# A change to a kernel

A Trainium2 kernel in Tile. Each change is traced through the code before it is run; then its result is given, and at the end why.

## The inputs

From the reference program:

~~~python
D_MODEL = 1024
BATCH = 1
SEQ = 256
DEPTH = 2
DN_HEADS = 4
DN_HEAD_DIM = 128
DN_WIDTH = DN_HEADS * DN_HEAD_DIM
DN_CONV = 4
DN_CHUNK = 64
SWA_HEADS = 8
SWA_HEAD_DIM = 64
SWA_WIDTH = SWA_HEADS * SWA_HEAD_DIM
DILATED_CONFIGS = ((128, 1), (512, 4), (2048, 16))
ATTN_BLOCK = 128
ROPE_THETA = 500000.0
ROPE_DIM = SWA_HEAD_DIM // 4
D_MIX = DN_WIDTH + SWA_WIDTH
IN_SPLITS = (3 * DN_WIDTH, DN_WIDTH, DN_HEADS, DN_HEADS, SWA_WIDTH, SWA_WIDTH, SWA_WIDTH)
IN_WIDTH = sum(IN_SPLITS)
D_FF = 2816
FFN_CONV = 3
NORM_EPS = 1e-6
DEPTH_2 = 1
HEAD_DIM = D_MODEL // 16
GLA_HEADS = 4
GLA_DK = HEAD_DIM // 2
GLA_DV = HEAD_DIM
GLA_GATE_RANK = 16
GLA_GATE_TAU = 16.0
GLA_CHUNK = 64
CONV_CH = 4 * HEAD_DIM
CONV_GROUPS = 4
CONV_WIDTH = 31
DIFF_HEADS = 4
DIFF_D = HEAD_DIM
Q_BLOCK = 128
D_MIX_2 = GLA_HEADS * GLA_DV + CONV_CH + DIFF_HEADS * 2 * DIFF_D
N_IN = sum(IN_SPLITS_2)
N_GROUPS = 4
EXPERTS_PER_GROUP = 4
N_EXPERTS = N_GROUPS * EXPERTS_PER_GROUP
TOP_K = 2
def setup_inputs(seed=0):
    out = dict(first_inputs(seed))
    for name, value in second_inputs(seed + 1).items():
        if name != "x":
            out[name + "_2"] = value
    return out
def setup_inputs(seed=0):
    import zlib
    import numpy as np
    out = dict(_drawn_inputs(seed))
    spreads = {}
    factors = {'post_ffn_norm': 2.752,
     'mix_norm_g_2': 5.645,
     'gla_gate_b_2': 8.0,
     'gla_norm_g_2': 42.7,
     'conv_b_2': 29.059,
     'conv_norm_g_2': 200.0,
     'conv_norm_b_2': 200.0,
     'diff_qnorm_g_2': 8.0,
     'diff_knorm_g_2': 8.0,
     'diff_lq2_2': 8.0,
     'diff_lk2_2': 8.0,
     'diff_subln_g_2': 153.756,
     'ffn_norm_g_2': 16.119,
     'router_group_b_2': 109.532,
     'router_expert_b_2': 135.128}
    for name, (base, spread) in spreads.items():
        noise = np.random.default_rng([zlib.crc32(name.encode()), seed]).standard_normal(out[name].shape)
        drawn = base * np.exp(spread * noise) if base else spread * noise
        out[name] = __import__('jax').numpy.asarray(drawn.astype(out[name].dtype))
    for name, factor in factors.items():
        out[name] = (out[name] * factor).astype(out[name].dtype)
    return out
~~~

## The kernel

This version passes the check below. Parts that the changes do not touch are left out, as marked.

~~~python
import math
from contextlib import ExitStack
import numpy as np
import concourse.bass as bass
import concourse.tile as tile
from concourse import mybir
from concourse._compat import with_exitstack
F32 = mybir.dt.float32
F32R = mybir.dt.float32r
I32 = mybir.dt.int32
AF = mybir.ActivationFunctionType
OP = mybir.AluOpType
AX = mybir.AxisListType
P = 128
S = 256
NT = 2
D = 1024
KT = 8
L1 = 2
FT = 22
START = 3
GENG = (1, 1)
# ... lines 23 to 26 left out
LATEF = 4
ORDERF = (4, 5, 6, 7, 8, 0, 1, 9, 10, 11, 2, 3, *range(12, 22))
DEPTH = 4
EARLY = 0
WR = 5
WH = 5
RING = 7
MORE = (None,) * 5 + ("grow", "hres")
AFTER = 4
KPOOL = ()
GAT = 1
XPOOL = 0
CUT0 = ((0, 512),)
CUT1 = ((512, 768), (768, 1024))
YUP = True
RSQ = (1.0, -0.5, 0.37499722695340487, -0.3125009091063101, 0.27502146815610246, -0.24676164253236588)
PIECES = 4
LAG = True
LAGW = 1
LAGN = 3
EVAC = (0, 1, 2, 3, 4, 5, 6, 7)
LAGB = None
LAGT = 0
LAGK = 7
LAGE = 2
POOLED0 = 0
FIRST = 1
BK0 = (4, 5)
BK1 = (4, 5)
RSW = 1
PS1 = (2, 0, 3, 1)
PSF = (2, 0, 3, 1)
WARM = 8
ORDER2 = "L0D1QG"
OUT2 = (4, 5, 6, 7, 2, 3, 0, 1)
POOLED = 5
POOL1 = 0
POOL2 = 0
POOLF = 0
NEG = -3.0e38
EPS = 1e-6
LAM_INIT = 0.8 - 0.6 * math.exp(-0.3 * 0)
C_ID, C_LE, C_GT = 0, 128, 256
C_DB, C_DC, C_CB = 384, 768, 1152
C_COS, C_SIN = 1536, 1552
C_IDX = 1568
C_IO = C_IDX + 8
C_GM = C_IO + 128
C_N = C_GM + 7 * 128
M_T, M_G = 0, 7 * 64
M_N = 7 * 64 + 7 * 128
A_PM, A_PF, A_DC, A_DO, A_FC, A_FB, A_N = 0, 8, 16, 64, 65, 197, 241
B_MN, B_FN, B_CW, B_CB, B_CG, B_CBB, B_GN, B_DQ, B_DK, B_SL, B_N = 0, 8, 16, 78, 80, 82, 84, 85, 86, 87, 88
def _constants():
# ... lines 81 to 86 left out
    for col, (i, j) in ((0, (p, f)), (128, (p + 128, np.arange(256)[None, :]))):
        n = j.shape[1]
        dist = i - j
        mult = np.where(dist >= 0, (dist <= 128) * 1.0 + (dist % 4 == 0) + (dist % 16 == 0), 0.0)
        c[:, C_DB + col:C_DB + col + n] = np.where(mult > 0, 0.0, NEG)
        c[:, C_DC + col:C_DC + col + n] = mult
        c[:, C_CB + col:C_CB + col + n] = np.where(dist >= 0, 0.0, NEG)
    pos = np.arange(S, dtype=np.float32)
    inv = np.float32(500000.0) ** (-np.arange(0, 16, 2, dtype=np.float32) / np.float32(16))
    ang = (pos[:, None] * inv[None, :]).astype(np.float32)
    for t in range(NT):
        c[:, C_COS + 8 * t:C_COS + 8 * t + 8] = np.cos(ang[t * 128:(t + 1) * 128])
# ... lines 99 to 115 left out
    def cols(a):
        return a.reshape(-1, 128).T
    def chan(w, c0):
        return w.reshape(KT, 128, -1)[:, :, c0:c0 + 128].transpose(1, 0, 2).reshape(128, 1024)
    def tok(w):
        return w.reshape(4, 2, 128, 512).transpose(0, 2, 1, 3).reshape(4, 128, 1024)
    def narrow(w):
        return w.reshape(KT, 128, -1).transpose(1, 0, 2).reshape(128, -1)
# ... lines 124 to 156 left out
    rw = np.concatenate([f["router_group_w_2"][0], f["router_expert_w_2"][0]], axis=1)
# ... lines 158 to 178 left out
SM_ALOG, SM_DT, SM_RB, SM_LQ, SM_LK, SM_N = 0, 8, 16, 36, 164, 292
class Weave:
    def __init__(self):
        self.now = 0.0
        self.chains = []
    def add(self, gen):
        self.chains.append([gen, 0.0, None])
    def run(self, filler):
        while True:
# ... lines 188 to 206 left out
            if moved:
                continue
            if filler is not None:
                try:
                    r = next(filler)
                except StopIteration:
                    filler = None
                    continue
                if r is not None:
                    self.now += r
                    continue
            t = [c[1] for c in self.chains if c[2] is None or c[2]()]
            if not t:
                assert filler is None and not self.chains, "the chains wait for each other"
                return
            self.now = max(self.now, min(t))
@with_exitstack
def emit(ctx, tc, A, out, stop=None, dbg=None):
    nc = tc.nc
    V, SC, G, T = nc.vector, nc.scalar, nc.gpsimd, nc.tensor
    H = 4
    cp = ctx.enter_context(tc.tile_pool(name="cp", bufs=1))
    wp = ctx.enter_context(tc.tile_pool(name="wp", bufs=5))
    psp = ctx.enter_context(tc.tile_pool(name="psp", bufs=1, space=bass.MemoryType.PSUM))
    xp = ctx.enter_context(tc.tile_pool(name="xp", bufs=1))
    cm = ctx.enter_context(tc.tile_pool(name="cm", bufs=3))
    pools = {"cm": cm, "xp": xp}
    common = {"half", "rsq_a", "rsq_b", "rs1", "ss", "ssum", "dg", "grow", "hres", "rv", "rows"}
    lasting = {"xh", "xl", "mh", "ml"}
    cnt = [0]
    def nm(s):
        cnt[0] += 1
        return f"{s}_{cnt[0]}"
    def bank(i):
        return psp.tile([P, 512], F32, name=nm(f"b{i}"), tag=f"b{i}")
    def tmp(shape, dt=F32, tag="t", bufs=None):
        return pools["cm" if tag in common else "xp" if tag in lasting else "tp"].tile(shape, dt, name=nm(tag), tag=tag, bufs=bufs)
    share = [0, 0]
    marks = []
    gate = []
    heads = []
    def phase(n=0):
        share[:] = n, 0
        st = ExitStack()
        pools["tp"] = st.enter_context(tc.tile_pool(name=nm("tp"), bufs=3))
        return st
    def tap(name, ap):
        if dbg and name in dbg:
            nc.sync.dma_start(dbg[name], ap)
    cst = cp.tile([P, C_GM], F32, name="cst")
    nc.scalar.dma_start(cst[:, :C_LE], A["cst"][:, :C_LE])
    gain0 = cp.tile([P, 8], F32, name="gain0")
    nc.scalar.dma_start(gain0, A["par"][0, :, A_PM:A_PM + 8])
    x = cp.tile([P, NT, D], F32, name="x")
    for c in (slice(0, D // 2), slice(D // 2, D)):
        nc.sync.dma_start(x[:, 0, c], A["x"][0, :, c])
    par = cp.tile([P, L1, A_N], F32, name="par")
    msk = cp.tile([P, M_N], mybir.dt.int8, name="msk")
    par2 = cp.tile([P, B_N], F32, name="par2")
    small = cp.tile([P, SM_N], F32, name="small")
    ones = cp.tile([P, 128], F32, name="ones")
    G.memset(ones, 1.0)
    ones1 = ones[:, 0:1]
    SC.activation(tmp([P, 1], tag="ssum"), ones1, AF.Square)
    warm = bank(7)
    for _ in range(WARM):
        T.matmul(warm[:, 0:128], ones, ones, start=True, stop=True)
    ident = cst[:, C_ID:C_ID + 128]
    le = cst[:, C_LE:C_LE + 128]
    gt = cst[:, C_GT:C_GT + 128]
    gtr = cp.tile([P, 128], F32R, name="gtr")
    def late_loads():
        nc.sync.dma_start(cst[:, C_LE:], A["cst"][:, C_LE:C_GM])
        SC.copy(gtr, gt)
        nc.sync.dma_start(par, A["par"].rearrange("l p n -> p l n"))
        nc.sync.dma_start(small, A["small"].to_broadcast([P, SM_N]))
        nc.sync.dma_start(par2, A["par2"])
        for c0, c1 in ((0, 672), (672, M_N)):
            mf = tmp([P, 672], tag="at", bufs=2)
            nc.sync.dma_start(mf[:, :c1 - c0], A["msk"][:, c0:c1])
            G.tensor_copy(msk[:, c0:c1], mf[:, :c1 - c0])
    def tr(o, i):
        T.transpose(o, i, ident[:i.shape[0], :i.shape[0]])
    def rsqrt(o, v):
        shp = list(v.shape)
        b = tmp(shp, tag="rsq_b")
        a = tmp(shp, tag="rsq_a")
        V.tensor_scalar(o.bitcast(I32), v.bitcast(I32), -0.5, 1597463007.0, op0=OP.mult, op1=OP.add)
        for _ in range(3):
            V.tensor_tensor(a, o, o, op=OP.mult)
            V.scalar_tensor_tensor(b, a, -0.5, v, op0=OP.mult, op1=OP.mult)
            V.scalar_tensor_tensor(o, b, 1.5, o, op0=OP.add, op1=OP.mult)
    def rsqrt1(ss, scale, o=None):
        c = tmp([P, 5], tag="rs1")
        u, y, q, e, v = (c[:, i:i + 1] for i in range(5))
        V.tensor_scalar(u, ss[:, 0:1], ss[:, 1:2], EPS / scale, op0=OP.add, op1=OP.add)
        V.tensor_scalar(y.bitcast(I32), u.bitcast(I32), -0.5, 1597463007.0, op0=OP.mult, op1=OP.add)
        V.tensor_scalar(q, y, y, None, op0=OP.mult)
        V.tensor_scalar(e, q, u, 1.0, op0=OP.mult, op1=OP.subtract)
        V.tensor_scalar(v, e, RSQ[5], RSQ[4], op0=OP.mult, op1=OP.add)
        for i in (3, 2, 1, 0):
            V.tensor_scalar(v, v, e, RSQ[i], op0=OP.mult, op1=OP.add)
        r = v if o is None else o
        V.tensor_scalar(r, v, y, scale ** -0.5, op0=OP.mult, op1=OP.mult)
        return r
    def low(l, src, h, eng):
        n = PIECES if eng is G else 1
        w = src.shape[-1] // n
        for i in range(n):
            c = slice(i * w, (i + 1) * w)
            eng.tensor_tensor(l[..., c], src[..., c], h[..., c].bitcast(F32), op=OP.subtract)
    def split(h, l, src, gain=None, eng=V):
        if gain is None:
            SC.copy(h, src)
            low(l, src, h, eng)
        else:
            i = SC.activation(h, src, AF.Identity, scale=gain)
            j = V.scalar_tensor_tensor(l, src, gain, h.bitcast(F32), op0=OP.mult, op1=OP.subtract)
            return i.ins, j.ins
    more = []
    def raw_tile():
        if more:
            more.append(more.pop(0))
            if more[-1]:
                return tmp([P, 1024], tag=more[-1], bufs=1)
        return wp.tile([P, 1024], F32, name=nm("wr"), tag="wr", bufs=WR)
    def weight(ap, eng=None, first=False, raw=None, to=None):
        if eng is None:
            share[1] += 1
            eng = G if share[0] and share[1] % share[0] == 0 else V
        if raw is None:
            raw = raw_tile()
            nc.sync.dma_start(raw, ap)
        h, l = to or (wp.tile([P, 1024], F32R, name=nm("wh"), tag="wh", bufs=WH),
                      wp.tile([P, 1024], F32R, name=nm("wl"), tag="wl", bufs=WH))
        last = gate.pop() if gate else None
        with tc.issue_after(last) if last else ExitStack():
            heads[:] = [(V.tensor_copy if first else SC.copy)(h, raw).ins]
        low(l, raw, h, eng)
        return h, l
    def narrow_w(ap, n):
        raw = tmp([P, KT, n], tag="nr", bufs=1)
        nc.sync.dma_start(raw, ap.rearrange("p (k c) -> p k c", k=KT))
        hl = tmp([P, KT, 2, n], F32R, tag="nh", bufs=1)
        split(hl[:, :, 0], hl[:, :, 1], raw)
        return hl.rearrange("p k j c -> p k (j c)")
    def narrow_gen(p, w, xT):
        xh, xl = xT
        n = w.shape[2]
        for k in range(KT):
            T.matmul(p[:n, :S], w[:, k, :], xh[:, k, :], start=k == 0, stop=False)
            T.matmul(p[:n // 2, :S], w[:, k, :n // 2], xl[:, k, :], start=False, stop=k == KT - 1)
            if k % 4 == 3:
                yield 0.9
    def mm3(o, ah, al, bh, bl, start, stop):
        T.matmul(o, ah, bh, start=start, stop=False)
        T.matmul(o, ah, bl, start=False, stop=False)
        T.matmul(o, al, bh, start=False, stop=stop)
    def xT_tiles(tag="x"):
        return (tmp([P, KT, S], F32R, tag=tag + "h", bufs=1), tmp([P, KT, S], F32R, tag=tag + "l", bufs=1))
    def square_sum(src, n):
        ss = tmp([P, 2], tag="ss")
        for i in range(2):
            junk = tmp([P, 512], tag="half")
            SC.activation(junk, src(i), AF.Square, accum_out=ss[:, i:i + 1])
        return ss
    def rows_in(t, xT, a, g, gain, done):
        xh, xl = xT
        yield lambda: ("out", t) in done and (t == 0 or g is not None or ("w", START) in done)
        after = tc.issue_after(heads[0]) if t and g is None else ExitStack()
        if g is not None:
            residual(t, a, g)
            yield (0, 4.5)
        ps = [bank(b) for b in ((BK0, BK1)[t] if g is not None else (4, 5, 6, 3))]
        nb = len(ps)
        at = [(k // (KT // nb), k % (KT // nb)) if (ALT0 if g is None else ALT1) else (k % nb, k // nb) for k in range(KT)]
        at = [ps[b][:, c * 128:(c + 1) * 128] for b, c in at]
        for k in range(KT):
            tr(at[k], x[:, t, k * 128:(k + 1) * 128])
        ins = []
        with after:
            for k in EVAC if g is not None else range(KT):
                ins.append(split(xh[:, k, t * 128:(t + 1) * 128], xl[:, k, t * 128:(t + 1) * 128],
                                 at[k], gain[:, k:k + 1]))
        marks[t:] = [ins]
        if g is not None and LAGW is not None and t == 0:
            gate[:] = [ins[LAGW][0]] + [None] * LAGN
        yield (0.86, 2.2)
        done.add(("x", t))
    def row_scales(nv, done, lag):
        rv, hv, R = nv
        for t in range(NT):
            yield lambda: ("x", max(t, RSW)) in done
            with ExitStack() as st:
                for i in ([marks[t if LAGT is None else LAGT][LAGK]] if lag is None else [marks[1][-1]] if lag else []):
                    for j in i[:LAGE]:
                        st.enter_context(tc.issue_after(j))
                r = rsqrt1(square_sum(lambda i: x[:, t, i * 512:(i + 1) * 512], 2), 1.0 / D, rv[:, t:t + 1])
            G.tensor_scalar(hv[:, t:t + 1], r, 0.5, None, op0=OP.mult)
            dg = tmp([P, 128], tag="dg")
            G.tensor_scalar(dg, ident, r, None, op0=OP.mult)
            yield (0, 6)
            p = bank(4 + t)
            T.matmul(p[:, 0:128], ones, dg, start=True, stop=True)
            SC.copy(R[:, t * 128:(t + 1) * 128], p[:, 0:128])
            yield (0.2, 3.1)
            done.add(("r", t))
    def boundary(xT, nv, a, row_ap, gain, done, lag=0):
        g = post_norm_rows(row_ap) if row_ap is not None else None
        return [rows_in(t, xT, a, g, gain, done) for t in range(NT)] + [row_scales(nv, done, lag)]
    def norm_values():
        return tmp([P, NT], tag="rv", bufs=2), tmp([P, NT], tag="rv", bufs=2), tmp([P, S], tag="rows", bufs=1)
    def wait(done, key):
        while key not in done:
            yield None
    def post_norm_rows(row_ap):
        g = tmp([P, 2, 512], tag="grow", bufs=1)
        for n in range(2):
            nc.sync.dma_start(g[:, n], row_ap[:, n * 512:(n + 1) * 512].to_broadcast([P, 512]))
        return [g[:, n] for n in range(2)]
    def residual(t, a, g):
        ss = square_sum(lambda n: a[t][n], 2)
        for n in range(2):
            V.tensor_tensor(a[t][n], a[t][n], g[n], op=OP.mult)
        r = rsqrt1(ss, 1.0 / D)
        for n in range(2):
            ns = slice(n * 512, (n + 1) * 512)
            V.scalar_tensor_tensor(x[:, t, ns], a[t][n], r, x[:, t, ns], op0=OP.mult, op1=OP.add)
    def chan_gen(p, w, xT):
        wh, wl = (a.rearrange("p (k c) -> p k c", k=KT) for a in w)
        xh, xl = xT
        n = wh.shape[2]
        for k in range(KT):
            mm3(p[:n, :S], wh[:, k, :], wl[:, k, :], xh[:, k, :], xl[:, k, :], k == 0, k == KT - 1)
            if k % 2:
                yield 0.66
    def tok_gen(a, chunks, xT):
        xh, xl = xT
        for kk in range(4):
            wh, wl = (v.rearrange("p (k c) -> p k c", k=2) for v in weight(chunks[kk]))
            for k2 in range(2):
                k = kk * 2 + k2
                for t in range(NT):
                    sl = slice(t * 128, (t + 1) * 128)
                    mm3(a[t], xh[:, k, sl], xl[:, k, sl], wh[:, k2, :], wl[:, k2, :], k == 0, k == KT - 1)
                    yield 0.65
    def tok_first(ps, chunks, xT, done, end, mid=None, ahead=None):
        xh, xl = xT
        ws = {}
        def part(j, kk, t):
            if (j, kk) not in ws:
                ws[j, kk] = [v.rearrange("p (k c) -> p k c", k=2) for v in (
                    ahead.pop(0) if ahead else weight(chunks[j][kk], G if len(ws) < (POOLED0 if mid else POOLED) else None, mid and len(ws) < FIRST))]
                if mid:
                    done.add(("w", len(ws)))
            wh, wl = ws[j, kk]
            for k2 in range(2):
                k = kk * 2 + k2
                sl = slice(t * 128, (t + 1) * 128)
                mm3(ps[j][t], xh[:, k, sl], xl[:, k, sl], wh[:, k2, :], wl[:, k2, :], k == 0, k == KT - 1)
# ... lines 467 to 487 left out
    def out_gen(a, chunks, mT, order, ready, held, late_k):
        xh, xl = mT
        def part(k, t, w):
            wh, wl = w
            sl = slice(t * 128, (t + 1) * 128)
            for n in range(2):
                ns = slice(n * 512, (n + 1) * 512)
                mm3(a[t][n], xh[:, k, sl], xl[:, k, sl], wh[:, ns], wl[:, ns], k == order[0], k == order[-1])
        for i, k in enumerate(order):
# ... lines 497 to 504 left out
            else:
                held.append(lambda k=k, w=w: part(k, 1, w))
    def turn(last, o, w, m, **kw):
        with tc.issue_after(last) if last is not None else ExitStack():
            return T.matmul(o, w, m, **kw).ins
    def scores(ps, qks):
        last = None
        for c0, c1, q0 in ((0, 128, 0), (128, 384, 128)):
            for p, (qT, kT) in zip(ps, qks):
                last = turn(last, p[:, c0:c1], qT[:, q0:q0 + 128], kT[:, 0:c1 - c0], start=True, stop=True)
    def probs(p, bias, n):
        sm = tmp([P, 384], tag="sm", bufs=n)
        mx = tmp([P, 2], tag="mx")
        V.tensor_tensor_reduce(sm[:, 0:128], p[:, 0:128], bias[:, 0:128], 1.0, NEG, op0=OP.add, op1=OP.max,
                               accum_out=mx[:, 0:1])
        V.tensor_tensor_reduce(sm[:, 128:384], p[:, 128:384], bias[:, 128:384], 1.0, NEG, op0=OP.add, op1=OP.max,
                               accum_out=mx[:, 1:2])
        nmx = tmp([P, 2], tag="nmx")
        V.tensor_scalar(nmx, mx, -0.125, None, op0=OP.mult)
        return sm, nmx
    QT = ((0, 128), (128, 384))
    def transpose_probs(b, sm):
        p = bank(b)
        for c in range(3):
            tr(p[:, c * 128:(c + 1) * 128], sm[:, c * 128:(c + 1) * 128])
        o = tmp([P, 384], tag="pT", bufs=3)
        SC.copy(o, p[:, :384])
        return o
    def mix_values(os, pTs, vs):
        last = None
        for c, i, p0, start, stop in ((0, 0, 0, True, True), (128, 0, 128, True, False), (128, 1, 256, False, True)):
            for o, pT, v in zip(os, pTs, vs):
                last = turn(last, o[:, c:c + 128], v[i], pT[:, p0:p0 + 128], start=start, stop=stop)
    def silu_half(o, h, tag, n):
        th = tmp([P, n], tag=tag)
        SC.activation(th, h, AF.Tanh)
        V.scalar_tensor_tensor(o, th, 1.0, h, op0=OP.add, op1=OP.mult)
    def silu_tok(a, n, o, hr):
        h = tmp([P, n], tag="half")
        SC.activation(h, a, AF.Identity, scale=hr)
        th = tmp([P, n], tag="half")
        SC.activation(th, h, AF.Tanh)
        V.scalar_tensor_tensor(o, th, 1.0, h, op0=OP.add, op1=OP.mult)
    def head_norm(o, nh, w, c=None, post=None):
        head_norms([o], nh, w, c, post)
# ... lines 550 to 567 left out
    def finish(held, done):
        for f in held:
            f()
            yield 1.3
        if held:
            done.add(("out", 1))
        held.clear()
    def mixer1(l, before, held, a0):
        pl = par[:, l]
        w = A["win"][l]
        done = {("out", 0)}
        env = {}
        def second_rows():
            nc.sync.dma_start(x[:, 1, :], A["x"][1])
            done.add(("out", 1))
# ... lines 583 to 597 left out
            def nb():
                fb[0] += 1
                return bank(fb[0] % 3)
            yield from finish(held, done)
            ps = [[bank(PS1[0]), bank(PS1[1])], [bank(PS1[2]), bank(PS1[3])]]
            def end(gi):
                for t in range(NT):
                    SC.activation(toks[gi][t], ps[gi][t], AF.Identity, scale=rv[:, t:t + 1])
                done.add("qk"[gi])
# ... lines 607 to 646 left out
        def conv(p, j, dst):
            q = tmp([P, S], tag="cr", bufs=2)
            V.tensor_tensor(q, p[:, :S], R, op=OP.mult)
            y = tmp([P, S], tag="cy")
            SC.activation(y, q, AF.Identity, scale=half[:, 4 * j + 3:4 * j + 4])
            for d in (1, 2, 3):
                V.scalar_tensor_tensor(y[:, d:], q[:, :S - d], half[:, 4 * j + 3 - d:4 * j + 4 - d], y[:, d:],
                                       op0=OP.mult, op1=OP.add)
            silu_half(dst, y, "cth", S)
# ... lines 656 to 704 left out
        def delta(gi):
            hs = (2 * gi, 2 * gi + 1)
            hsl = slice(2 * gi, 2 * gi + 2)
            A_, B_ = 3 + gi, 5
# ... lines 709 to 723 left out
            TT = tmp([P, NT, 2, 128], tag="TT", bufs=2)
            RR = tmp([P, NT, 2, 128], tag="RR", bufs=2)
# ... lines 726 to 776 left out
            def step_p(lv):
                s = 1 << lv
                pq = bank(A_)
                tv = TTu.rearrange("p u (b j s) -> p u b j s", j=2, s=s)
                for u in range(4):
                    T.matmul(pq[:, u * 64:(u + 1) * 64], atu[:, u, 0, :], tv[:, u, :, 0, :], start=True, stop=True)
                pn = tmp([P, 4, 64], tag="pn")
                SC.activation(pn, pq[:, :256].rearrange("p (h s) -> p h s", h=4), AF.Copy, scale=-1.0)
                return pq, tv, pn
            def step_r():
                rp = bank(B_)
                for u in range(4):
                    tr(rp[:, u * 128:(u + 1) * 128], TTu[:, u, :])
                V.tensor_copy(RRu, rp.rearrange("p (h s) -> p h s", h=4))
# ... lines 791 to 834 left out
            def two(p, c0, pairs):
                for hh in range(2):
                    for n, (x_, y_) in enumerate(pairs):
                        T.matmul(p[:, c0 + hh * 128:c0 + (hh + 1) * 128], x_(hh), y_(hh), start=n == 0,
                                 stop=n == len(pairs) - 1)
                return p[:, c0:c0 + 256].rearrange("p (h s) -> p h s", h=2)
# ... lines 841 to 953 left out
        done = {("out", 0)}
# ... lines 955 to 960 left out
        def down(i, ah, al, w, ts):
            wh, wl = w
            for t in ts:
                sl = slice(t * 128, (t + 1) * 128)
                for n in range(2):
                    ns = slice(n * 512, (n + 1) * 512)
                    mm3(a[t][n], ah[:, sl], al[:, sl], wh[:, ns], wl[:, ns], i == order[0], i == order[-1])
        def down_any(i, ah, al):
            if i == order[0]:
                a[0][:] = [bank(0), bank(1)]
                a[1][:] = [bank(6), bank(7)]
            w = weight(A["down"][l, i])
            if i < FT - LATEF:
                down(i, ah, al, w, (0, 1))
            else:
                down(i, ah, al, w, (0,))
                late.append(lambda: down(i, ah, al, w, (1,)))
        def conv(j, p, rows=None):
            if rows is not None:
                q = tmp([P, S], tag="fq", bufs=4)
                V.tensor_tensor(q, p, rows, op=OP.mult)
                p = q
            u = tmp([P, S], tag="fu", bufs=4)
            cw = pl[:, A_FC + 3 * j:A_FC + 3 * j + 3]
            SC.activation(u, p, AF.Identity, scale=cw[:, 2:3], bias=pl[:, A_FB + j:A_FB + j + 1])
            for d in (1, 2):
                V.scalar_tensor_tensor(u[:, d:], p[:, :S - d], cw[:, 2 - d:3 - d], u[:, d:], op0=OP.mult, op1=OP.add)
            return u
        def act(i, us):
            SC.activation(us[0], us[0], AF.Gelu_apprx_tanh)
            V.tensor_tensor(us[0], us[0], us[1], op=OP.mult)
            n = order.index(i) % KT
            ah, al = sh[:, n, :], sl_[:, n, :]
            split(ah, al, us[0])
            return ah, al
# ... lines 996 to 999 left out
            def end(gi):
                for t in range(NT):
                    rows[gi][t] = tmp([P, 512], tag=f"fr{gi}", bufs=2)
                    SC.activation(rows[gi][t], ps[gi][t], AF.Identity, scale=rv[:, t:t + 1])
# ... lines 1004 to 1032 left out
    def mixer2(before, held, a0):
        w = A["win2"]
        done = {("out", 0)}
# ... lines 1036 to 1070 left out
        def nb():
            fb[0] += 1
            return bank(fb[0] % 3)
        def gate_part():
            p = nb()
            yield from narrow_gen(p, glw, xT)
            V.tensor_tensor(lr[:32], p[:32, :S], R[:32], op=OP.mult)
            done.add("lr")
        def gla_part():
            p = bank(0)
            yield from chan_gen(p, weight(w[0]), xT)
            V.scalar_tensor_tensor(gqT, p[:, :S], 32.0 ** -0.5, R, op0=OP.mult, op1=OP.mult)
            p = bank(1)
            yield from chan_gen(p, weight(w[1]), xT)
            V.tensor_tensor(gkT, p[:, :S], R, op=OP.mult)
            done.add("gk")
        def conv_part(ct):
            pa = nb()
            yield from chan_gen(pa, weight(w[2 + 2 * ct]), xT)
            pg = nb()
            yield from chan_gen(pg, weight(w[3 + 2 * ct]), xT)
            th = tmp([P, S], tag="cth")
            V.tensor_tensor(th, pg[:, :S], R, op=OP.mult)
            SC.activation(th, th, AF.Tanh, scale=0.5)
            V.scalar_tensor_tensor(th, th, 1.0, pa[:, :S], op0=OP.add, op1=OP.mult)
            V.tensor_tensor(zp[:, ct, 30:], th, R, op=OP.mult)
            done.add(("zp", ct))
        def diff_part():
            p = [nb(), nb()]
            yield from tok_gen(p, w[18:22], xT)
            for t in range(NT):
                SC.activation(toks[2][t], p[t], AF.Identity, scale=rv[:, t:t + 1])
            done.add("v")
        def value_part():
            p = [bank(0), bank(1)]
            yield from tok_gen(p, w[6:10], xT)
            for t in range(NT):
                SC.activation(gv[t], p[t][:, 0:256], AF.Identity, scale=rv[:, t:t + 1])
                silu_tok(p[t][:, 256:512], 256, gog[t], hv[:, t:t + 1])
            done.add("gv")
# ... lines 1111 to 1115 left out
            def end(gi):
                for t in range(NT):
                    SC.activation(toks[gi][t], ps[gi][t], AF.Identity, scale=rv[:, t:t + 1])
                done.add("qk"[gi])
# ... lines 1120 to 1127 left out
        def conv(ct):
            yield lambda: ("zp", ct) in done
            yield (0, 0.8)
            y = yc[:, ct, :]
            SC.activation(y, zp[:, ct, 0:S], AF.Identity, scale=cwh[:, 31 * ct:31 * ct + 1], bias=par2[:, B_CB + ct:B_CB + ct + 1])
            for j in range(1, 31):
                V.scalar_tensor_tensor(y, zp[:, ct, j:j + S], cwh[:, 31 * ct + j:31 * ct + j + 1], y,
                                       op0=OP.mult, op1=OP.add)
                if j % 3 == 0:
                    yield (0, 2.0)
            done.add(("yc", ct))
# ... lines 1139 to 1167 left out
        def gla():
# ... lines 1169 to 1189 left out
            def level_x(X, half, t):
# ... lines 1191 to 1195 left out
                F = tmp([P, 4, 128], tag="gF", bufs=2)
# ... lines 1197 to 1206 left out
            X = tmp([P, 4, S], tag="gX", bufs=2)
# ... lines 1208 to 1387 left out
    def onehot(o, v, idx):
        n = v.shape[1]
        m = tmp([P, n], tag="ohm")
        k = tmp([P, n], tag="ohk")
        V.tensor_reduce(m, v, axis=AX.X, op=OP.max)
        for t in range(n):
            V.scalar_tensor_tensor(o[:, t], v[:, t], m[:, t:t + 1], idx, op0=OP.is_equal, op1=OP.mult)
        V.tensor_reduce(k, o, axis=AX.X, op=OP.max)
        for t in range(n):
            V.tensor_scalar(o[:, t], idx, k[:, t:t + 1], None, op0=OP.is_equal)
        return m
    def moe(held, a):
        E, C = 16, 64
        PAIRS = E // 2
        idx = cst[:, C_IDX:C_IDX + 4]
        io1 = cst[:, C_IO:C_IO + C]
        gain = par2[:, B_FN:B_FN + 8]
        rw = tmp([P, KT, 20], tag="rw", bufs=1)
        nc.sync.dma_start(rw.rearrange("p k e -> p (k e)"), A["rw"])
        V.tensor_tensor(rw, rw, gain[:, :, None].to_broadcast([P, KT, 20]), op=OP.mult)
        identr = tmp([P, 128], F32R, tag="identr", bufs=1)
        SC.copy(identr, ident)
        xsh = tmp([P, NT, D], F32R, tag="xh", bufs=1)
        xsl = tmp([P, NT, D], F32R, tag="xl", bufs=1)
        rl = tmp([P, NT, 20], tag="rlog", bufs=1)
        rows = tmp([P, NT], tag="rv", bufs=2)
        goh = tmp([P, NT, 4], tag="goh", bufs=1)
        mem = tmp([P, NT, 4, 4], tag="mem", bufs=1)
        pos = tmp([P, NT, E], tag="pos", bufs=1)
        whl = tmp([P, NT, 2, 5], F32R, tag="whl", bufs=1)
        gs2 = tmp([P, PAIRS, 2, 5], tag="gs2", bufs=1)
        gs = tmp([P, PAIRS, 5], tag="gs", bufs=1)
        share = tmp([P, PAIRS], tag="share", bufs=1)
        sel = tmp([P, NT, E, C], F32R, tag="sel", bufs=1)
        selT = tmp([P, PAIRS, S], F32R, tag="selT", bufs=1)
        xgs = [tmp([P, KT, 4 * C], tag="xg", bufs=2)]
        done = {("out", 0)}
        slots_of = [("hres", 1), ("grow", 1), ("er", RING), ("wr", WR), ("wh", WH), ("wl", WH), ("mh", 2), ("ml", 2)]
        ring = [tag for tag, n in slots_of for _ in range(n)]
        parts = {"mh": [], "ml": []}
        queue, at = [], [0]
        def place():
            tag = ring[at[0] % len(ring)]
            at[0] += 1
            if tag in ("wr", "wh", "wl"):
                return wp.tile([P, D], F32, name=nm("ew"), tag=tag, bufs=WR if tag == "wr" else WH)
            if tag in parts:
                if not parts[tag]:
                    both = tmp([P, 2, D], tag=tag, bufs=1)
                    parts[tag].extend(both[:, j] for j in range(2))
                return parts[tag].pop(0)
            return tmp([P, D], tag=tag, bufs=RING if tag == "er" else 1)
# ... lines 1440 to 1442 left out
                order += [A["egu"][2 * q + i, kk] for kk in range(4) for i in range(2)]
            if q:
                order += [A["edn"][2 * q - 2 + i, j] for j in range(2) for i in range(2)]
        todo = []
        def fetch(n=1):
            for _ in range(min(n, len(todo))):
                queue.append(place())
                nc.sync.dma_start(queue[-1], todo.pop(0))
        def choose(t, es, src):
            V.tensor_tensor(sel[:, t, es], io1[:, None, :].to_broadcast([P, es.stop - es.start, C]),
                            src[:, es, None].to_broadcast([P, es.stop - es.start, C]), op=OP.is_equal)
        def gather(r, ps, ks, t):
            for n, src in enumerate((xsh, xsl)):
                for i, k in enumerate(ks):
                    p = ps[i // 2][:, (i % 2) * 256:(i % 2 + 1) * 256]
                    T.matmul(p, src[:, t, k * 128:(k + 1) * 128], sel[:, t, 4 * r:4 * r + 4, :].rearrange("p e s -> p (e s)"),
                             start=t == 0 and n == 0 and i % 2 == 0, stop=t == 1 and n == 1 and i % 2 == 1)
        def gathered(xg, ps, ks):
            for i, k in enumerate(ks):
                src = ps[i // 2][:, (i % 2) * 256:(i % 2 + 1) * 256]
                if i // 2 % 2:
                    V.tensor_scalar(xg[:, k], src, gain[:, k:k + 1], None, op0=OP.mult)
                else:
                    SC.activation(xg[:, k], src, AF.Identity, scale=gain[:, k:k + 1])
        got = []
        greatest = {}
        def route():
            for t in range(NT):
                yield lambda: ("out", t) in done
                ss = tmp([P, 2], tag="ss")
                for n in range(2):
                    ns = slice(n * 512, (n + 1) * 512)
                    V.tensor_tensor(x[:, t, ns], a[t][n], x[:, t, ns], op=OP.add)
                    junk = tmp([P, 512], tag="half")
                    SC.activation(junk, x[:, t, ns], AF.Square, accum_out=ss[:, n:n + 1])
                yield (0, 2.8)
                xr = tmp([P, KT, 128], tag="xr", bufs=1)
                for kb in range(2):
                    p = bank(2 + 4 * t + kb)
                    for k4 in range(4):
                        k = kb * 4 + k4
                        tr(p[:, k4 * 128:(k4 + 1) * 128], x[:, t, k * 128:(k + 1) * 128])
                    (SC.copy if kb else V.tensor_copy)(xr[:, kb * 4:kb * 4 + 4], p.rearrange("p (k s) -> p k s", k=4))
                r = rsqrt1(ss, 1.0 / D, rows[:, t:t + 1])
                split(xsh[:, t], xsl[:, t], x[:, t, :])
                yield (0.9, 0.8)
                p = bank(t)
                for k in range(KT):
                    T.matmul(p[:20, 128:256], rw[:, k, :], xr[:, k, :], start=k == 0, stop=k == KT - 1)
                lT = tmp([20, 128], tag="dg")
                (V.tensor_copy if t == 0 else SC.copy)(lT, p[:20, 128:256])
                yield (0.9, 0.2)
                tr(p[:, 0:20], lT)
                V.scalar_tensor_tensor(rl[:, t], p[:, 0:20], r, small[:, SM_RB:SM_RB + 20], op0=OP.mult, op1=OP.add)
                greatest["g", t] = onehot(goh[:, t:t + 1], rl[:, t:t + 1, 0:4], idx)
                n = [P, 1, 4]
                o1, o2, e2, el = (tmp(n, tag=tag) for tag in ("o1", "o2", "e2", "el"))
                es = tmp([P, 4, 4], tag="es")
                V.tensor_tensor(es, rl[:, t, 4:20].rearrange("p (g e) -> p g e", g=4),
                                goh[:, t, :, None].to_broadcast([P, 4, 4]), op=OP.mult)
                V.tensor_reduce(el[:, 0], es.rearrange("p g e -> p e g"), axis=AX.X, op=OP.add)
                greatest["e", t] = onehot(o1, el, idx)
                V.scalar_tensor_tensor(e2, o1, NEG, el, op0=OP.mult, op1=OP.add)
                onehot(o2, e2, idx)
                V.tensor_tensor(o1, o1, o2, op=OP.add)
                V.tensor_tensor(mem[:, t], goh[:, t, :, None].to_broadcast([P, 4, 4]), o1.to_broadcast([P, 4, 4]), op=OP.mult)
                greatest["m", t] = el, o1
                done.add(("mem", t))
                yield (0.1, 3.5)
                if t == 1:
                    got.extend(bank(2 + i) for i in range(4))
                    gather(0, got, range(KT), 0)
                    yield (1.9, 0)
                pp = p[:, 32:48]
                if t:
                    T.matmul(pp, ones, mem[:, 0].rearrange("p g e -> p (g e)"), start=True, stop=False)
                m = mem[:, t].rearrange("p g e -> p (g e)")
                T.matmul(pp, le, m, start=t == 0, stop=True)
                V.tensor_tensor(pos[:, t], pp, m, op=OP.mult)
                choose(t, slice(0, 4), pos[:, t])
                yield (0.3, 0.8)
                if t == 1:
                    gather(0, got, range(KT), 1)
                    yield (1.9, 0.1)
        def shares(t):
            yield lambda: ("mem", t) in done
            m, z, den = (tmp([P, 1], tag=tag) for tag in ("smx", "smz", "smd"))
            e4, ep, eo = (tmp([P, 1, 4], tag=tag) for tag in ("e4", "ep", "eo"))
            r = rows[:, t:t + 1]
            el, o = greatest["m", t]
            V.tensor_scalar(m, greatest["g", t], -1.0, None, op0=OP.mult)
            SC.activation(e4[:, 0], rl[:, t, 0:4], AF.Exp, bias=m, accum_out=z)
            m2 = tmp([P, 1], tag="sm2")
            V.tensor_scalar(m2, greatest["e", t], -1.0, None, op0=OP.mult)
            SC.activation(ep[:, 0], el[:, 0], AF.Exp, bias=m2)
            V.reciprocal(z, z)
            V.tensor_tensor(z, z, r, op=OP.mult)
            yield (0, 1.0)
            V.tensor_tensor_reduce(eo[:, 0], o[:, 0], ep[:, 0], 1.0, 0.0, op0=OP.mult, op1=OP.add, accum_out=den)
            V.reciprocal(den, den)
            V.tensor_scalar(eo, eo, den, z, op0=OP.mult, op1=OP.mult)
            split(whl[:, t, 0, 0:4], whl[:, t, 1, 0:4], eo[:, 0])
            split(whl[:, t, 0, 4:5], whl[:, t, 1, 4:5], r)
        todo.extend(order)
        fetch(len(ring))
        wv = Weave()
        wv.add(route())
        for t in range(NT):
            wv.add(shares(t))
        wv.run(finish(held, done))
        gathered(xgs[0], got, range(KT))
        for t in range(NT):
            choose(t, slice(4, E), pos[:, t])
        def slots():
            p = bank(3)
            for q in range(PAIRS):
                for t in range(NT):
                    T.matmul(p[:, q * 10:q * 10 + 10], sel[:, t, 2 * q:2 * q + 2, :].rearrange("p e s -> p (e s)"),
                             whl[:, t].rearrange("p j e -> p (j e)"), start=t == 0, stop=t == NT - 1)
            V.tensor_copy(gs2.rearrange("p q j e -> p (q j e)"), p[:, 0:10 * PAIRS])
# ... lines 1563 to 1568 left out
        def sel_T(qs, b):
            p = bank(b)
            for i, q in enumerate(qs):
                for t in range(NT):
                    c = (i * 2 + t) * 128
                    T.matmul(p[:, c:c + 128], sel[:, t, 2 * q:2 * q + 2, :].rearrange("p e s -> p (e s)"), identr,
                             start=True, stop=True)
            SC.copy(selT[:, qs[0]:qs[-1] + 1, :], p.rearrange("p (q s) -> p q s", q=2))
        halves = (slice(0, C), slice(C, 2 * C))
        def up(q, between=()):
            p = bank(q % 2)
            xg = xgs[q // 2]
            last = None
            for kk in range(4):
                ws = [queue.pop(0).rearrange("p (k c) -> p k c", k=2) for _ in range(2)]
                for k2 in range(2):
                    k = kk * 2 + k2
                    for i, w in enumerate(ws):
                        c = (q % 2 * 2 + i) * C
                        last = turn(last, p[halves[i]], xg[:, k, c:c + C], w[:, k2, :], start=k == 0, stop=k == KT - 1)
                fetch(2)
                for f in between[kk:kk + 1]:
                    if f is not None:
                        f()
            sg = tmp([P, 256], tag="sg", bufs=2)
# ... lines 1594 to 1597 left out
        def flip(hd):
            pt = bank(2)
            for j in range(2):
                tr(pt[:, j * 128:(j + 1) * 128], hd[:, j * 128:(j + 1) * 128])
            ah = tmp([P, 2, 128], tag="ah", bufs=2)
            SC.copy(ah, pt[:, 0:256].rearrange("p (j s) -> p j s", j=2))
            return ah
        def down(ah, cuts=(0, 1)):
            ys = [bank(4), bank(5)]
            last = None
            ws = [[queue.pop(0) for _ in range(2)] for _ in range(2)]
            yh, yl = (tmp([P, D], F32R, tag=tag, bufs=2) for tag in ("yh", "yl"))
            steps = [(j, n) for j in range(2) for n in range(2)] if cuts else [(j, n) for n in range(2) for j in range(2)]
            for j, n in steps:
                ns = slice(n * 512, (n + 1) * 512)
                for i in range(2):
                    last = turn(last, ys[n][halves[i]], ah[:, j, halves[i]], ws[j][i][:, ns], start=j == 0, stop=j == 1)
            fetch(4)
            for n in range(2):
                ns = slice(n * 512, (n + 1) * 512)
                split(yh[:, ns], yl[:, ns], ys[n])
            return yh, yl
        def scatter(gys, banks, last=False):
            rows_of = [(q, y) for q, yy in gys for y in yy]
            for i, (n, t) in enumerate((n, t) for n in range(2) for t in range(NT)):
                ns = slice(n * 512, (n + 1) * 512)
                p = bank(banks[i % len(banks)])
                for m, (q, y) in enumerate(rows_of):
                    T.matmul(p, selT[:, q, t * 128:(t + 1) * 128], y[:, ns], start=m == 0, stop=m == len(rows_of) - 1)
                V.tensor_tensor(x[:, t, ns], p, x[:, t, ns], op=OP.add)
                if last:
                    (nc.scalar if t else nc.sync).dma_start(out[t][:, ns], x[:, t, ns])
        def next_rows(r, b, ks):
            def f():
                if len(xgs) == r:
                    xgs.append(tmp([P, KT, 4 * C], tag="xg", bufs=2))
                ps = [bank(i) for i in b]
                for t in range(NT):
                    gather(r, ps, ks, t)
                gathered(xgs[r], ps, ks)
            return f
        def experts():
            state = {}
            def turned(q):
                def f():
                    state["ah"] = flip(state.pop("hd"))
                return f
# ... lines 1645 to 1663 left out
        def rest():
            for again in range(1, S // C):
                late = tmp([P, NT, E], tag="late", bufs=2)
                V.tensor_scalar(late, pos, float(-C * again), None, op0=OP.add)
                for t in range(NT):
                    choose(t, slice(0, E), late[:, t])
                todo.extend(order)
                fetch(len(ring))
                del xgs[:]
                for ks in (range(4), range(4, 8)):
                    next_rows(0, (6, 7), ks)()
                experts()
# ... lines 1676 to 1688 left out
    def store():
        for t in range(NT):
            nc.sync.dma_start(out[t], x[:, t, :])
    def step(row_ap, gain):
        return lambda xT, nv, a, done: boundary(xT, nv, a, row_ap, gain, done, int(LAG) if row_ap is None else LAGB)
    def row(i):
        return A["rows"][:, i * D:(i + 1) * D]
    def stopped(name, held, a, i):
        if stop != name:
            return False
        with phase():
            done = {("out", 0)}
            wv = Weave()
            for c in boundary(xT_tiles(), norm_values(), a, row(i), par[:, 0, 0:8], done, LAGB):
                wv.add(c)
            wv.run(finish(held, done))
        store()
        return True
    with phase(POOL1):
        held, a = mixer1(0, step(None, gain0), [], None)
# ... lines 1709 to 1719 left out
        held, a = mixer2(step(row(2 * L1 - 1), par2[:, B_MN:B_MN + 8]), held, a)
# ... lines 1721 to 1730 left out
def kernel(**inputs):
# ... lines 1732 to 1735 left out
    A = {}
    feed = {}
    for name, a in arrays.items():
        feed[f"in_{name}"] = a
        A[name] = nc.dram_tensor(f"in_{name}", a.shape, mybir.dt.from_np(a.dtype), kind="ExternalInput").ap()
    out = nc.dram_tensor("out_0_dram", (NT, 128, D), F32, kind="ExternalOutput").ap()
# ... lines 1742 to 1746 left out
~~~

## The check

Each version is built for the chip and then run in the instruction-level simulator with its race detector on. The run must end, and the outputs must be finite and agree with the reference within bounds. A version can fail by a data race, a semaphore race, a deadlock, NaN or inf, wrong values, a read of memory that it has not written, or a refusal by the build. The simulator fills memory that was never written with NaN and refuses most reads of bytes that still belong to an earlier tile. Tile gives a tile its slot at its first write; tiles of one tag take their slots in the order in which the code first writes them, while other ready work may be reordered; a deadlock over slots is found when the kernel is built.

## Change 1, to the kernel above

~~~diff
--- before.py
+++ after.py
@@ -57,6 +57,8 @@
 PS1 = (2, 0, 3, 1)
 PSF = (2, 0, 3, 1)
 WARM = 8
+IDLE_R = 8
+IDLE = 6
 ORDER2 = "L0D1QG"
 OUT2 = (4, 5, 6, 7, 2, 3, 0, 1)
 POOLED = 5
@@ -286,7 +288,7 @@
             nc.sync.dma_start(mf[:, :c1 - c0], A["msk"][:, c0:c1])
             G.tensor_copy(msk[:, c0:c1], mf[:, :c1 - c0])
     def tr(o, i):
-        T.transpose(o, i, ident[:i.shape[0], :i.shape[0]])
+        return T.transpose(o, i, ident[:i.shape[0], :i.shape[0]]).ins
     def rsqrt(o, v):
         shp = list(v.shape)
         b = tmp(shp, tag="rsq_b")
@@ -336,12 +338,18 @@
             eng = G if share[0] and share[1] % share[0] == 0 else V
         if raw is None:
             raw = raw_tile()
-            nc.sync.dma_start(raw, ap)
+            for c in (slice(0, D // 2), slice(D // 2, D)) if first else (slice(0, D),):
+                nc.sync.dma_start(raw[:, c], ap[:, c])
         h, l = to or (wp.tile([P, 1024], F32R, name=nm("wh"), tag="wh", bufs=WH),
                       wp.tile([P, 1024], F32R, name=nm("wl"), tag="wl", bufs=WH))
+        if first:
+            for c in (slice(0, D // 2), slice(D // 2, D)):
+                V.tensor_copy(h[:, c], raw[:, c])
+                low(l[:, c], raw[:, c], h[:, c], eng)
+            return h, l
         last = gate.pop() if gate else None
         with tc.issue_after(last) if last else ExitStack():
-            heads[:] = [(V.tensor_copy if first else SC.copy)(h, raw).ins]
+            heads[:] = [SC.copy(h, raw).ins]
         low(l, raw, h, eng)
         return h, l
     def narrow_w(ap, n):
@@ -382,7 +390,11 @@
         at = [(k // (KT // nb), k % (KT // nb)) if (ALT0 if g is None else ALT1) else (k % nb, k // nb) for k in range(KT)]
         at = [ps[b][:, c * 128:(c + 1) * 128] for b, c in at]
         for k in range(KT):
-            tr(at[k], x[:, t, k * 128:(k + 1) * 128])
+            last = tr(at[k], x[:, t, k * 128:(k + 1) * 128])
+        if g is None and t == 0:
+            idle = bank(7)
+            for _ in range(IDLE):
+                last = turn(last, idle[:, 0:128], ones, ones, start=True, stop=True)
         ins = []
         with after:
             for k in EVAC if g is not None else range(KT):
@@ -1449,14 +1461,15 @@
                 queue.append(place())
                 nc.sync.dma_start(queue[-1], todo.pop(0))
         def choose(t, es, src):
-            V.tensor_tensor(sel[:, t, es], io1[:, None, :].to_broadcast([P, es.stop - es.start, C]),
-                            src[:, es, None].to_broadcast([P, es.stop - es.start, C]), op=OP.is_equal)
+            return V.tensor_tensor(sel[:, t, es], io1[:, None, :].to_broadcast([P, es.stop - es.start, C]),
+                            src[:, es, None].to_broadcast([P, es.stop - es.start, C]), op=OP.is_equal).ins
         def gather(r, ps, ks, t):
             for n, src in enumerate((xsh, xsl)):
                 for i, k in enumerate(ks):
                     p = ps[i // 2][:, (i % 2) * 256:(i % 2 + 1) * 256]
-                    T.matmul(p, src[:, t, k * 128:(k + 1) * 128], sel[:, t, 4 * r:4 * r + 4, :].rearrange("p e s -> p (e s)"),
-                             start=t == 0 and n == 0 and i % 2 == 0, stop=t == 1 and n == 1 and i % 2 == 1)
+                    ins = T.matmul(p, src[:, t, k * 128:(k + 1) * 128], sel[:, t, 4 * r:4 * r + 4, :].rearrange("p e s -> p (e s)"),
+                                   start=t == 0 and n == 0 and i % 2 == 0, stop=t == 1 and n == 1 and i % 2 == 1).ins
+            return ins
         def gathered(xg, ps, ks):
             for i, k in enumerate(ks):
                 src = ps[i // 2][:, (i % 2) * 256:(i % 2 + 1) * 256]
@@ -1465,6 +1478,7 @@
                 else:
                     SC.activation(xg[:, k], src, AF.Identity, scale=gain[:, k:k + 1])
         got = []
+        chosen = []
         greatest = {}
         def route():
             for t in range(NT):
@@ -1475,7 +1489,7 @@
                     V.tensor_tensor(x[:, t, ns], a[t][n], x[:, t, ns], op=OP.add)
                     junk = tmp([P, 512], tag="half")
                     SC.activation(junk, x[:, t, ns], AF.Square, accum_out=ss[:, n:n + 1])
-                yield (0, 2.8)
+                yield (0, 1.3)
                 xr = tmp([P, KT, 128], tag="xr", bufs=1)
                 for kb in range(2):
                     p = bank(2 + 4 * t + kb)
@@ -1484,15 +1498,12 @@
                         tr(p[:, k4 * 128:(k4 + 1) * 128], x[:, t, k * 128:(k + 1) * 128])
                     (SC.copy if kb else V.tensor_copy)(xr[:, kb * 4:kb * 4 + 4], p.rearrange("p (k s) -> p k s", k=4))
                 r = rsqrt1(ss, 1.0 / D, rows[:, t:t + 1])
-                split(xsh[:, t], xsl[:, t], x[:, t, :])
+                split(xsh[:, t], xsl[:, t], x[:, t, :], eng=G)
                 yield (0.9, 0.8)
                 p = bank(t)
                 for k in range(KT):
-                    T.matmul(p[:20, 128:256], rw[:, k, :], xr[:, k, :], start=k == 0, stop=k == KT - 1)
-                lT = tmp([20, 128], tag="dg")
-                (V.tensor_copy if t == 0 else SC.copy)(lT, p[:20, 128:256])
-                yield (0.9, 0.2)
-                tr(p[:, 0:20], lT)
+                    last = T.matmul(p[:, 0:20], xr[:, k, :], rw[:, k, :], start=k == 0, stop=k == KT - 1).ins
+                yield (1.7, 0)
                 V.scalar_tensor_tensor(rl[:, t], p[:, 0:20], r, small[:, SM_RB:SM_RB + 20], op0=OP.mult, op1=OP.add)
                 greatest["g", t] = onehot(goh[:, t:t + 1], rl[:, t:t + 1, 0:4], idx)
                 n = [P, 1, 4]
@@ -1511,7 +1522,11 @@
                 yield (0.1, 3.5)
                 if t == 1:
                     got.extend(bank(2 + i) for i in range(4))
-                    gather(0, got, range(KT), 0)
+                    with tc.issue_after(last):
+                        last = gather(0, got, range(KT), 0)
+                    idle = bank(7)
+                    for _ in range(IDLE_R):
+                        last = turn(last, idle[:, 0:128], ones, ones, start=True, stop=True)
                     yield (1.9, 0)
                 pp = p[:, 32:48]
                 if t:
@@ -1519,13 +1534,18 @@
                 m = mem[:, t].rearrange("p g e -> p (g e)")
                 T.matmul(pp, le, m, start=t == 0, stop=True)
                 V.tensor_tensor(pos[:, t], pp, m, op=OP.mult)
-                choose(t, slice(0, 4), pos[:, t])
+                chosen[:] = [choose(t, slice(0, 4), pos[:, t])]
                 yield (0.3, 0.8)
+                if t == 1:
+                    done.add("sel")
                 if t == 1:
                     gather(0, got, range(KT), 1)
                     yield (1.9, 0.1)
         def shares(t):
-            yield lambda: ("mem", t) in done
+            yield lambda: "sel" in done
+            with tc.issue_after(chosen[-1]):
+                share_of(t)
+        def share_of(t):
             m, z, den = (tmp([P, 1], tag=tag) for tag in ("smx", "smz", "smd"))
             e4, ep, eo = (tmp([P, 1, 4], tag=tag) for tag in ("e4", "ep", "eo"))
             r = rows[:, t:t + 1]
@@ -1537,7 +1557,6 @@
             SC.activation(ep[:, 0], el[:, 0], AF.Exp, bias=m2)
             V.reciprocal(z, z)
             V.tensor_tensor(z, z, r, op=OP.mult)
-            yield (0, 1.0)
             V.tensor_tensor_reduce(eo[:, 0], o[:, 0], ep[:, 0], 1.0, 0.0, op0=OP.mult, op1=OP.add, accum_out=den)
             V.reciprocal(den, den)
             V.tensor_scalar(eo, eo, den, z, op0=OP.mult, op1=OP.mult)
~~~

### Trace

1. Hunks in order.
 - `IDLE_R = 8`, `IDLE = 6`: matmul counts.
 - `tr` returns `.ins`.
 - `weight`: the DMA is sliced; a `first` weight is copied and subtracted in two halves on V, returning before `gate` and `heads`. Tags wr, wh, wl.
 - `rows_in`: six dummy matmuls into `bank(7)`.
 - `choose` and `gather` return instructions.
 - `route`: shorter yield; `split(..., eng=G)`; the router matmul writes `p[:, 0:20]` directly, dropping `lT` (tag dg) and its transpose; `issue_after` around `gather(0, ...)`; eight dummy matmuls into bank 7; `chosen`; key `"sel"`.
 - `shares`: waits on `"sel"` instead of `("mem", t)` and runs a plain `share_of(t)` under `issue_after(chosen[-1])`. One yield is removed.

2. Halved first weight: do the pieces cover everything? Slices 0:512 and 512:1024 of raw, h and l are each written. The halved first weight is subtracted on V, so `low` has n = 1 and width 512. The remaining weights use `slice(0, D)`, all 1024 columns. Every byte of h and l has a writer before `mm3`.

3. Is `heads[0]` set when `rows_in` for t = 1 reads it? The first weight no longer sets it. That generator waits for `("w", START)` with START = 3, and `FIRST = 1`, so the second and third weights take the `heads[:] = [SC.copy(h, raw).ins]` path on the printed lines. The body of `tok_first` is partly left out. The printed part fills `heads` before the read.

4. Idle matmuls in `rows_in`: bank 7 last held `warm`, written only by PE matmuls. `ones` is written by `G.memset(ones, 1.0)`. The layer-0 transposes use banks 4, 5, 6, 3. `turn` is defined in `emit` before `mixer1` is called. Each matmul has start=True and stop=True, and nobody reads the result. `last` is the eighth transpose, on the same engine, so the edges point forwards only.

5. Router matmul: stationary `xr[:, k, :]` is [128 channels, 128 tokens] and moving `rw[:, k, :]` is [128, 20]. By the Trainium skill's TensorE page the product is lhsT.T @ rhs, so the result is [128 tokens, 20], which is what the removed transpose gave. k = 0 starts, k = 7 stops. The next group in that bank, `pp = p[:, 32:48]`, clears bits but not data, and `p[:, 0:20]` is already complete by then. `rl[:, t]` takes the same values as before.

6. `split(xsh[:, t], xsl[:, t], x[:, t, :], eng=G)`: GpSimd must not touch PSUM. All three operands are SBUF tiles, and `PIECES = 4` gives four slices of 256 columns. Legal and complete.

7. Bank 7 in `route`: at t = 1, `bank(2 + 4 * t + kb)` is banks 6 and 7, and bank 7 is drained by `SC.copy` into `xr`. The idle tile follows it in the tag order. `got` holds 2 to 5 and `p` is bank 1, so there is no overlap. The edge from the last router matmul to `gather(0, ...)` goes forwards: the router matmul needs only `xr` and `rw`. This closes.

8. Delayed `shares`: which tiles must now live longer? `share_of(0)` reads `greatest["g", 0]` and `greatest["e", 0]`, and `el, o = greatest["m", 0]`. The `"g"` and `"e"` entries are the `m` that `onehot` returns: `m = tmp([P, n], tag="ohm")`. The tag is in neither `common` nor `lasting`, so it comes from the pool `tp`, made with `bufs=3`; `bufs=None` at the call leaves 3 slots.

9. Count the ohm tiles. At t = 0:
 - M1 from `greatest["g", 0] = onehot(...)`
 - M2 from `greatest["e", 0] = onehot(o1, el, idx)`
 - M3 from `onehot(o2, e2, idx)`, whose return is dropped

 At t = 1 come M4 (g), M5 (e), M6. M3 is free after its `is_equal` reads. M1 and M2 are free only after their last readers: in `share_of(0)`, `V.tensor_scalar(m, greatest["g", t], -1.0, ...)` for M1 and `V.tensor_scalar(m2, greatest["e", t], -1.0, ...)` for M2.

10. When may those readers run? Before the change, `shares(0)` waited on `("mem", 0)`, with no link to t = 1. Now `yield lambda: "sel" in done` passes only after `if t == 1: done.add("sel")`. At that time `chosen[:] = [choose(t, slice(0, 4), pos[:, t])]` holds the t = 1 instruction, on V. `with tc.issue_after(chosen[-1])` places an edge from that `choose` to every V instruction in `share_of(0)`, both readers included. So M1 and M2 stay held until `choose(1)` has been issued.

11. What does `choose(1)` need? It reads `pos[:, 1]`, from `V.tensor_tensor(pos[:, t], pp, m, ...)`. There m is `mem[:, 1]`, built from `goh[:, 1]` (needs M4) and `o1` (needs M5). Two cases for the slots:
 - Slots in strict rotation: M4 takes M1's slot and waits for `share_of(0)`.
 - Any free slot: M4 takes M3's slot. M4 is itself read in `share_of(1)`, so it is held too. M5 then finds M1, M2 and M4 in all three slots and waits.

 Either way the chain closes: M4 or M5 needs a slot, the slot needs the readers in `share_of(0)`, the readers follow `choose(1)`, which needs `pos[:, 1]`, then `mem[:, 1]`, then M4 or M5.

12. Can reordering break the loop? Every link is a data dependence, a slot release that depends on all accessors, or the explicit V edge. Even without that edge, V work reordered early would be needed; the edge forbids it. Later uses of the tag cannot help, since M5 comes first in tag order.

13. Do other tags in the delayed block fail likewise? `el` and `o1` have 3 slots and two tiles each, both held, which fits. `rows`, `rl` and `whl` have columns for both t. The temporaries smx, smz, smd, e4, ep, eo and sm2 have two tiles each in 3 slots. Only ohm, with four tiles needed at once, exceeds its 3.

14. Weighing: the arithmetic of the router, the halved weight, the GpSimd split and both idle groups close on printed lines. The ohm slot cycle is independent of schedule, and it is met when the scheduler allocates slots, before any simulated value. The forecast is a deadlock over the `ohm` slots, found when the kernel is built.

Verdict before the run: it deadlocks (chance of passing: 4 in 100).

### Result

The version deadlocked.

~~~text
DeadlockException: Deadlock detected!
Tile hres_2016_10296 (needed by I-10297, InstDMACopy from kernel.py::1462) is waiting for a slot of tag 'hres' of pool 'cm' (bufs=1); all of that tag's slots are held by hres_1929_9955.
Tile grow_2017_10298 (needed by I-10299, InstDMACopy from kernel.py::1462) is waiting for a slot of tag 'grow' of pool 'cm' (bufs=1); all of that tag's slots are held by grow_1930_9957.
Tile ew_2038_10427 (needed by I-10428, InstDMACopy from kernel.py::1462) is waiting for a slot of tag 'wr' of pool 'wp' (bufs=5); all of that tag's slots are held by ew_1938_9973, ew_1939_9975, ew_1940_9977, ew_1941_9979, ew_1942_9981.
Tile ohm_1989_10169 (needed by I-10171, InstTensorReduce from kernel.py::1404) is waiting for a slot of tag 'ohm' of pool 'tp_1912' (bufs=3); all of that tag's slots are held by ohm_1963_10067, ohm_1970_10080, ohm_1982_10156.
Tile b6_2028_10370 (needed by I-10372, InstMatmult from kernel.py::1470) is waiting for a slot of tag 'b6' of pool 'psp' (bufs=1); all of that tag's slots are held by b6_2024_10340.
Tile b7_2029_10371 (needed by I-10374, InstMatmult from kernel.py::1470) is waiting for a slot of tag 'b7' of pool 'psp' (bufs=1); all of that tag's slots are held by b7_2025_10341.
Tile b2_2032_10396 (needed by I-10397, InstMatmult from kernel.py::1593) is waiting for a slot of tag 'b2' of pool 'psp' (bufs=1); all of that tag's slots are held by b2_1993_10184.
Tile er_2018_10304 (needed by I-10305, InstDMACopy from kernel.py::1462) is waiting for a slot of tag 'er' of pool 'tp_1912' (bufs=7); all of that tag's slots are held by er_1931_9959, er_1932_9961, er_1933_9963, er_1934_9965, er_1935_9967, er_1936_9969, er_1937_9971.
Tile ew_2045_10454 (needed by I-10455, InstDMACopy from kernel.py::1462) is waiting for a slot of tag 'wh' of pool 'wp' (bufs=5); all of that tag's slots are held by ew_1943_9983, ew_1944_9985, ew_1945_9987, ew_1946_9989, ew_1947_9991.
[cut]
~~~

## Trying a fix

Steps 8 to 11 found it. The ohm line names M5 (`ohm_1989_10169`) waiting while M1, M2 and M4 (`ohm_1963_10067`, `ohm_1970_10080`, `ohm_1982_10156`) hold all three slots. M6 must also precede `choose(1)`, so five slots are needed, not four.

~~~diff
--- before.py
+++ after.py
@@ -1400,5 +1400,5 @@
     def onehot(o, v, idx):
         n = v.shape[1]
-        m = tmp([P, n], tag="ohm")
+        m = tmp([P, n], tag="ohm", bufs=5)
         k = tmp([P, n], tag="ohk")
         V.tensor_reduce(m, v, axis=AX.X, op=OP.max)
~~~

Four maxima stay live until the delayed shares, and the fifth slot serves M3 and then M6, whose reads do not wait for `choose(1)`. The tags `el` and `o1` hold two tiles in three slots. Two more one-column slots add little to pool `tp`, though its total is not printed. A second fault in the left-out lines or in the bank order remains possible, but the printed edges close. Chance of passing: 88 in 100.

The patched version passed the check.

The run confirms that five slots of `ohm` are enough for the build and the simulated check; the patched version was not run on a chip. The patch cures the fault and keeps both `issue_after` edges, giving up only two more one-column slots in pool `tp`. Another place to mend may be `with tc.issue_after(chosen[-1])` in `shares`, at the cost of that chosen order. No run tested another hunk alone.

## Why change 1 failed

A slot is freed only after all accessors of its tile, and `issue_after` adds an edge for that engine's instructions in the block; both rules come from Tile. Before the change, `shares(0)` waited only on `("mem", 0)` and no edge tied its readers to t = 1, so the two t = 0 maxima could be released before the tag was needed again.

On a chip. The build stops while the instructions are being ordered, so no program exists and nothing reaches a chip.

The trace in hindsight. The forecast of a deadlock was right. Steps 9 to 11 decided it and hold: the V edge from `choose` closes the cycle. The message bears out the second case of step 11 and rules out strict rotation, which that step left open. Step 13 counts four tiles needed at once; M6 makes it five slots, as the first try says. The patched version keeps the halved weight, the GpSimd split, the direct router matmul, both idle groups and the delayed shares, and passes with all of them together, in the simulator only. Step 3 still rests partly on the left-out body of `tok_first`, as it says.

To carry over. When an explicit issue order is put before a block that reads older tiles, count the tiles of each tag that stay live until that block, add the greatest number of short-lived ones that are live at once before it, and check whether the instruction it follows needs another tile of the same tag.
